# A change to a kernel

A Trainium2 kernel in raw Bass for eight cores. Each change is traced through the code before it is run; then its result is given, and at the end why.

## The inputs

From the reference program:

~~~python
D_MODEL = 1024
BATCH = 4
SEQ = 8192
DEPTH = 1
RET_HEADS = 4
RET_DK = 128
RET_DV = 256
RET_CHUNK = 128
SWA_HEADS = 8
SWA_KV_HEADS = 2
SWA_DH = 64
WINDOW = 128
D_FF = 4 * D_MODEL
EPS = 1e-6
RET_QK = RET_HEADS * RET_DK
RET_V = RET_HEADS * RET_DV
SWA_Q = SWA_HEADS * SWA_DH
SWA_KV = SWA_KV_HEADS * SWA_DH
IN_SPLITS = (RET_QK, RET_QK, RET_V, RET_V, SWA_Q, SWA_KV, SWA_KV, D_MODEL, D_MODEL)
D_IN = sum(IN_SPLITS)
SPLIT_IDX = tuple(int(i) for i in np.cumsum(IN_SPLITS)[:-1])
def setup_inputs(seed: int = 0) -> dict:
    key = jax.random.key(seed)
    ks = jax.random.split(key, 13)
    f32 = jnp.float32
    def dense(k, fan_in, fan_out):
        return jax.random.normal(k, (DEPTH, fan_in, fan_out), f32) * (fan_in ** -0.5)
    def gain(k):
        return 1.0 + 0.02 * jax.random.normal(k, (DEPTH, D_MODEL), f32)
    return {
        "x": jax.random.normal(ks[0], (BATCH, SEQ, D_MODEL), f32),
        "pre_mix_norm": gain(ks[1]),
        "w_in": dense(ks[2], D_MODEL, D_IN),
        "w_ret_out": dense(ks[3], RET_V, D_MODEL),
        "w_swa_out": dense(ks[4], SWA_Q, D_MODEL),
        "w_out": dense(ks[5], D_MODEL, D_MODEL),
        "sinks": 0.5 * jax.random.normal(ks[6], (DEPTH, SWA_HEADS), f32),
        "post_mix_norm": gain(ks[7]),
        "pre_mlp_norm": gain(ks[8]),
        "w_up": dense(ks[9], D_MODEL, D_FF),
        "w_down": dense(ks[10], D_FF, D_MODEL),
        "post_mlp_norm": gain(ks[11]),
    }
~~~

## The kernel

This version passes the check below. Parts that the changes do not touch are left out, as marked.

~~~python
import numpy as np
import ml_dtypes
import concourse.bass as bass
import concourse.mybir as mybir
from concourse.bass_utils import run_bass_kernel_spmd
F32 = mybir.dt.float32
BF16 = mybir.dt.bfloat16
ALU = mybir.AluOpType
AF = mybir.ActivationFunctionType
# ... lines 10 to 16 stand in the diff
QR, KR, VR, GR, QS, KS, VS = 0, 512, 1024, 2048, 3072, 3584, 3712
def _consts(first_half):
    H = 4
    C = 128
    lg = np.log(1.0 - np.exp2(-5.0 - np.arange(H, dtype=np.float64)))
    i = np.arange(C, dtype=np.float64)
    dk = 128.0 ** -0.5
    diff = i[None, :] - i[:, None]
    DT = np.zeros((C, H, C))
    for h in range(H):
        DT[:, h, :] = np.where(diff >= 0, np.exp(lg[h] * np.where(diff >= 0, diff, 0.0)), 0.0) * dk
    GQ = np.zeros((C, H, C))
    for h in range(H):
        GQ[:, h, :] = np.exp(lg[h] * (i + 1.0))[None, :]
    KD = np.zeros((C, H, C))
    for h in range(H):
        KD[:, h, :] = (np.exp(lg[h] * (C - 1.0 - i)) * dk)[:, None]
    cd = [float(np.exp(lg[h] * C)) for h in range(H)]
    Hq = 8
    slopes = np.exp2(-8.0 / Hq * np.arange(1, Hq + 1, dtype=np.float64))
    E = np.zeros((2, 2, C, 4, C))
    for g in range(2):
        for r in range(4):
            sl = slopes[g * 4 + r]
            dist = i[None, :] - i[:, None]
            E[g, 1, :, r, :] = np.where(dist >= 0, np.exp(-sl * np.where(dist >= 0, dist, 0.0)), 0.0)
            dist = i[None, :] + 128.0 - i[:, None]
            E[g, 0, :, r, :] = np.where(dist < 128, np.exp(-sl * np.where(dist < 128, dist, 0.0)), 0.0)
# ... lines 45 to 50 stand in the diff
        c_gq=GQ.reshape(C, 512).astype(np.float32),
        c_kd=KD.reshape(C, 512).astype(np.float32),
# ... lines 53 to 58 stand in the diff
        self.nc = nc
        self.off = 16384 + 256
        self.n = 0
    def __call__(self, shape, dtype, name):
        nb = 4 if dtype == F32 else 2
        for s in shape[1:]:
            nb *= s
        t = self.nc.alloc_sbuf_tensor_at("%s_%d" % (name, self.n), list(shape), dtype, offset=self.off)
        self.n += 1
        self.off += (nb + 31) // 32 * 32
        assert self.off <= 229376, ("SBUF overflow", self.off)
        return t
    def ring(self, n, shape, dtype, name):
        return [self(shape, dtype, name) for _ in range(n)]
def build():
    nc = bass.Bass("TRN2", target_bir_lowering=False)
    _, cd = _consts(True)
    Tn = NT * 128
# ... lines 77 to 83 stand in the diff
    w_o_d = din("w_out", [D, D])
    w_up_d = din("w_up", [D, 4096])
    w_dn_d = din("w_down", [4096, D])
    g_pre_d = din("pre_mix_norm", [1, D])
    g_pm_d = din("post_mix_norm", [1, D])
    g_pl_d = din("pre_mlp_norm", [1, D])
    g_pml_d = din("post_mlp_norm", [1, D])
    sinks_d = din("sinks", [1, 8])
    c_dt_d = din("c_dt", [128, 512])
    c_gq_d = din("c_gq", [128, 512])
# ... lines 94 to 99 stand in the diff
    retT_d = nc.dram_tensor("retT_s", [NT, 128, 8 * 128], BF16, kind="Internal").ap()
    swaT_d = nc.dram_tensor("swaT_s", [NT, 128, 4 * 128], BF16, kind="Internal").ap()
    sem = nc.alloc_semaphore
    bank = [nc.alloc_psum_tensor("bank%d" % i, [128, 512], F32) for i in range(8)]
    bankh = [b[:].bitcast(BF16) for b in bank]
    sb = Sb(nc)
    ident = sb([128, 128], BF16, "ident")
    epst = sb([128, 1], F32, "eps")
    junk = sb([128, 1024], BF16, "junk")
    base = sb.off
    winA = sb([128, 8, 3840], BF16, "winA")
    gpre = sb([128, D], F32, "gpre")
    c_dt = sb([128, 512], F32, "c_dt")
    c_gq = sb([128, 512], F32, "c_gq")
    c_kd = sb([128, 512], F32, "c_kd")
    c_e = sb([128, 2048], F32, "c_e")
    c_e0 = sb([128, 1024], F32, "c_e0")
# ... lines 117 to 127 stand in the diff
    qsT = sb.ring(2, [128, 4, 128], BF16, "qsT")
    ksT = sb.ring(3, [128, 128], BF16, "ksT")
    vs = sb.ring(3, [128, 128], BF16, "vs")
    kdec = sb.ring(2, [128, 512], BF16, "kdec")
# ... lines 132 to 135 left out
    ret = sb.ring(2, [128, 1024], BF16, "ret")
    retT = sb.ring(2, [128, 8, 128], BF16, "retT")
    es = sb.ring(2, [128, 512], F32, "es")
    pT = sb.ring(4, [128, 512], BF16, "pT")
    dn = sb.ring(2, [128, 512], F32, "dn")
    dn2 = sb.ring(2, [128, 512], F32, "dn2")
    swaT = sb.ring(2, [128, 512], BF16, "swaT")
    gst = sb.ring(2, [128, 4, 6], F32, "gnst")
    gmv = sb.ring(2, [128, 4, 2], F32, "gnmv")
    grs = sb.ring(2, [128, 4], F32, "gnrs")
# ... lines 146 to 151 stand in the diff
    wg = sb([128, 8, 2048], BF16, "wg")
    wo = sb([128, 8, 1024], BF16, "wo")
    gpm = sb([128, D], F32, "gpm")
    xTg = sb.ring(2, [128, 8, 512], BF16, "xTg")
# ... lines 156 to 162 left out
    xres = sb.ring(3, [128, D], F32, "xres")
    xo = sb.ring(2, [128, D], F32, "xo")
    bss = sb.ring(4, [128, 4], F32, "bss")
    brs = sb.ring(4, [128, 4], F32, "brs")
    sb.off = base
    wup = sb([128, 8, 4096], BF16, "wup")
    wdn = sb([128, 32, 1024], BF16, "wdn")
    gpl = sb([128, D], F32, "gpl")
    gpml = sb([128, D], F32, "gpml")
    cxin = sb.ring(2, [128, D], F32, "cxin")
    cxs = sb.ring(2, [128, D], BF16, "cxs")
    cxT = sb.ring(2, [128, 8, 256], BF16, "cxT")
    rr = sb.ring(2, [128, 256], F32, "rr")
    uT = sb([128, 32, 256], BF16, "uT")
    cxres = sb.ring(2, [128, D], F32, "cxres")
    cxo = sb.ring(2, [128, D], F32, "cxo")
    css = sb.ring(4, [128, 4], F32, "css")
# ... lines 180 to 185 stand in the diff
    ld_xin = [sem("ld_xin%d" % i) for i in range(4)]
    po_init = sem("po_init")
    ac_sk8 = sem("ac_sk8")
    ve_sink = sem("ve_sink")
    ac_ss, ac_rs, ve_rc, ve_xs = sem("ac_ss"), sem("ac_rs"), sem("ve_rc"), sem("ve_xs")
    pe_tr, ac_xT = sem("pe_tr"), sem("ac_xT")
    pe_qr, pe_kr, pe_qs, pe_ksvs, pe_krt, pe_v, pe_g = [sem("pe_" + n) for n in ("qr", "kr", "qs", "ksvs", "krt", "v", "g")]
    ac_qr, ve_qd, ve_kr, ac_qs, ve_ks, ve_vs, ve_kd, ac_v, ve_v, ac_g = [
        sem(n) for n in ("ac_qr", "ve_qd", "ve_kr", "ac_qs", "ve_ks", "ve_vs", "ve_kd", "ac_v", "ve_v", "ac_g")]
    pe_rs, ve_pt, pe_ss, ac_es, po_p = sem("pe_rs"), sem("ve_pt"), sem("pe_ss"), sem("ac_es"), sem("po_p")
    pe_o, ve_bs, ve_ba, ac_gr, ve_g1, ve_g2, ac_on, ve_ret = [
        sem(n) for n in ("pe_o", "ve_bs", "ve_ba", "ac_gr", "ve_g1", "ve_g2", "ac_on", "ve_ret")]
    pe_kv, ve_S, ac_sb = sem("pe_kv"), sem("ve_S"), sem("ac_sb")
    pe_sw, ve_dn, ve_d2, ve_sw = sem("pe_sw"), sem("ve_dn"), sem("ve_d2"), sem("ve_sw")
    pe_rt, ve_rT = sem("pe_rt"), sem("ve_rT")
    st_swaT = [sem("st_swaT%d" % i) for i in range(2)]
    st_xT = [sem("st_xT%d" % i) for i in range(3)]
    st_retT = [sem("st_retT%d" % i) for i in range(2)]
    ld_wro, ld_wso, ld_wg, ld_wo, ld_gpm = [sem("ld_" + n) for n in ("wro", "wso", "wg", "wo", "gpm")]
    ld_bx = [sem("ld_bx%d" % i) for i in range(2)]
    ld_br = [sem("ld_br%d" % i) for i in range(2)]
    ld_bs = [sem("ld_bs%d" % i) for i in range(2)]
    ld_xres = [sem("ld_xres%d" % i) for i in range(3)]
    st_x1 = [sem("st_x1_%d" % i) for i in range(2)]
    pe_yr, pe_ys, pe_gr, pe_gs, pe_z = sem("pe_yr"), sem("pe_ys"), sem("pe_gr"), sem("pe_gs"), sem("pe_z")
    ac_sgr, ac_sgs, ve_t1, ve_t2, po_m = sem("ac_sgr"), sem("ac_sgs"), sem("ve_t1"), sem("ve_t2"), sem("po_m")
    ac_bs, ve_bsum, ac_brs, ve_brc, ve_xo, po_xo = [
        sem(n) for n in ("ac_bs", "ve_bsum", "ac_brs", "ve_brc", "ve_xo", "po_xo")]
    ld_wup = [sem("ld_wup%d" % i) for i in range(4)]
    ld_wdn = [sem("ld_wdn%d" % i) for i in range(4)]
    ld_gc = sem("ld_gc")
    ld_cx = [sem("ld_cx%d" % i) for i in range(2)]
    ld_cr = [sem("ld_cr%d" % i) for i in range(2)]
    st_out = [sem("st_out%d" % i) for i in range(2)]
    ac_css, ac_crs, ve_crc, ve_cxs, pe_ctr, ac_cxT = [
        sem(n) for n in ("ac_css", "ac_crs", "ve_crc", "ve_cxs", "pe_ctr", "ac_cxT")]
    pe_up, ac_rr, po_u, pe_dn = sem("pe_up"), sem("ac_rr"), sem("po_u"), sem("pe_dn")
    ac_ds, ve_dsum, ac_drs, ve_drc, ve_co, po_co = [
        sem(n) for n in ("ac_ds", "ve_dsum", "ac_drs", "ve_drc", "ve_co", "po_co")]
# ... lines 225 to 236 left out
    def after_second(e):
        e.wait_ge(pe_z, 2 * NT)
        e.wait_ge(ac_brs, NT)
        e.wait_ge(ve_xo, 2 * NT)
# ... lines 241 to 249 stand in the diff
                                   identity=ident[:])
            ins.then_inc(done, 1)
        def tr(i):
            pe.wait_ge(ve_xs, i + 1)
            if i >= 1:
                pe.wait_ge(ac_xT, i)
            if i - 1 >= NP:
                pe.wait_ge(ve_qd, i - NP)
            transposes(5, xs[i % 2], pe_tr)
        def tok(i, c0, n, b, off, done):
            for k in range(8):
                ins = pe.matmul(bank[b][:, off:off + n], lhsT=xT[i % 3][:, k, :], rhs=winA[:, k, c0:c0 + n],
                                start=(k == 0), stop=(k == 7))
            if done is not None:
                ins.then_inc(done, 1)
        def feat(i, c0, nt, b, done):
            for t in range(nt):
                for k in range(8):
                    ins = pe.matmul(bank[b][:, t * 128:(t + 1) * 128], lhsT=winA[:, k, c0 + t * 128:c0 + (t + 1) * 128],
                                    rhs=xT[i % 3][:, k, :], start=(k == 0), stop=(k == 7))
            if done is not None:
                ins.then_inc(done, 1)
        def proj(i):
            c = i - NP
            pe.wait_ge(ac_xT, i + 1)
            if c >= 0:
                pe.wait_ge(ld_qr, 16 * 8)
# ... lines 277 to 283 left out
                feat(i, KR, 4, 6, pe_kr)
                pe.wait_ge(ld_qs, 16 * 32)
                pe.wait_ge(ve_vs, c + 1)
                feat(i, QS, 4, 7, pe_qs)
            if c >= -1:
                pe.wait_ge(ld_ksvs, 16 * 8)
# ... lines 290 to 293 left out
            pe.wait_ge(ld_kr, 16 * 8)
# ... lines 295 to 298 left out
            tok(i, KR, 512, 0, 0, pe_krt)
            pe.wait_ge(ld_vr, 16 * 8)
# ... lines 301 to 304 left out
            tok(i, VR, 512, 1, 0, pe_v)
            if c >= 1:
                pe.wait_ge(ac_es, 4 * (c - 1) + 2)
            elif i >= 2:
                pe.wait_ge(ve_S, 4 * (i - 2) + 2)
            elif i == 1:
                pe.wait_ge(ve_v, 1)
            tok(i, VR + 512, 512, 2, 0, pe_v)
            if c >= 0:
# ... lines 314 to 321 stand in the diff
                tok(i, GR + 512, 512, 4, 0, pe_g)
        def scores(c):
            pe.wait_ge(ve_kr, c + 1)
# ... lines 325 to 327 left out
            else:
                pe.wait_ge(ve_kd, NP + 1)
            for h in range(4):
                ins = pe.matmul(bank[0][:, h * 128:(h + 1) * 128], lhsT=krT[c % 2][:, h, :], rhs=qrT[c % 2][:, h, :],
                                start=True, stop=True)
            ins.then_inc(pe_rs, 1)
            pe.wait_ge(ac_qs, c + 1)
            pe.wait_ge(ve_ks, c + 2)
            for j in range(4):
                g, blk = divmod(j, 2)
                if j == 0:
                    if c >= 1:
                        pe.wait_ge(ac_on, 4 * (c - 1) + 4)
                    else:
                        pe.wait_ge(ac_v, NP + 1)
                elif j == 1:
                    pe.wait_ge(ve_S, 4 * (c + NP - 1) + 2)
                elif j == 2:
                    pe.wait_ge(ve_S, 4 * (c + NP - 1) + 4)
# ... lines 347 to 354 left out
        def o_gn(c):
            i = c + NP
# ... lines 357 to 361 left out
            for h in range(4):
# ... lines 363 to 371 left out
                ins = pe.matmul(dst, lhsT=qdT[c % 2][:, h, :], rhs=Sbf[c % 2][:, h * 256:(h + 1) * 256],
                                start=False, stop=True)
                if h % 2 == 1:
                    ins.then_inc(pe_o, 1)
        def kv(i):
# ... lines 377 to 379 left out
            for h in range(4):
                if h == 0:
                    if i + 1 < NI:
                        pe.wait_ge(ve_v, i + 2)
                    if i >= NP:
                        pe.wait_ge(ac_es, 4 * (i - NP) + 2)
                if h == 2:
                    if i + 1 >= NP and i + 1 < NI:
                        pe.wait_ge(ac_g, 2 * (i + 1 - NP) + 1)
                    if i >= NP:
                        pe.wait_ge(ac_es, 4 * (i - NP) + 3)
                    if i >= 1:
                        pe.wait_ge(ve_S, 4 * (i - 1) + 4)
                ins = pe.matmul(bank[2 + h // 2][:, (h % 2) * 256:(h % 2 + 1) * 256],
                                lhsT=kdec[i % 2][:, h * 128:(h + 1) * 128], rhs=v[i % 2][:, h * 256:(h + 1) * 256],
                                start=True, stop=True)
                if h % 2 == 1:
                    ins.then_inc(pe_kv, 1)
        def swaout(c):
# ... lines 399 to 402 left out
            if c + NP + 2 < NI:
                pe.wait_ge(ac_xT, c + NP + 3)
            elif c + NP + 1 < NI:
# ... lines 406 to 408 left out
            for g in range(2):
# ... lines 410 to 412 left out
                for blk in range(2):
                    ins = pe.matmul(bank[5][g * 64:(g + 1) * 64, :], lhsT=ones64[:], rhs=pT[g * 2 + blk][:],
                                    start=(blk == 0), stop=(blk == 1))
            ins.then_inc(pe_sw, 1)
        def ret_tr(c):
            pe.wait_ge(ve_ret, c + 1)
            if c + 2 < NT:
                pe.wait_ge(ve_kr, c + 3)
            else:
                pe.wait_ge(ve_rT, c)
            transposes(6, ret[c % 2], pe_rt)
        tr(0)
        proj(0)
        tr(1)
        for i in range(NI):
            c = i - NP
            if c >= 0:
                scores(c)
            if i + 1 < NI:
                proj(i + 1)
            if i + 2 < NI:
                tr(i + 2)
# ... lines 435 to 438 left out
                if c >= 1:
                    ret_tr(c - 1)
            else:
# ... lines 442 to 448 stand in the diff
            act.wait_ge(ld_xin[i % 4], 16 * (i // 4 + 1))
            if i >= 2:
                act.wait_ge(pe_tr, i - 1)
            act.activation(out=xs[i % 2][:], in_=xin[i % 4][:], func=AF.Square,
                           accum_out=fss[i % 4][:, 0:1]).then_inc(ac_ss, 1)
            act.wait_ge(ac_ss, i + 1)
            act.activation(out=frs[i % 4][:, 0:1], in_=fss[i % 4][:, 0:1], func=AF.Sqrt, scale=1.0 / D,
                           bias=epst[:, 0:1]).then_inc(ac_rs, 1)
        def tr(i):
            act.wait_ge(pe_tr, i + 1)
            c = i - NP
            if c >= 3:
                act.wait_ge(pe_g, 2 * (c - 3) + 2)
            elif i >= 3:
                act.wait_ge(pe_v, 2 * (i - 3) + 2)
            if c >= 3:
                act.wait_ge(st_xT[c % 3], 16 * (c // 3))
            act.copy(out=xT[i % 3][:], in_=bankh[5][:, 0:1024].rearrange("p (k t) -> p k t", k=8)).then_inc(ac_xT, 1)
        def proj(i):
            c = i - NP
            if c >= 0:
# ... lines 470 to 472 left out
                act.copy(out=qrT[c % 2][:].rearrange("p h t -> p (h t)"), in_=bank[5][:]).then_inc(ac_qr, 1)
# ... lines 474 to 476 left out
                act.copy(out=qsT[c % 2][:].rearrange("p h t -> p (h t)"), in_=bank[7][:]).then_inc(ac_qs, 1)
# ... lines 478 to 480 left out
            act.copy(out=v[i % 2][:, 0:512], in_=bank[1][:]).then_inc(ac_v, 1)
# ... lines 482 to 488 left out
        def scores(c):
            for j in range(4):
# ... lines 491 to 493 left out
                act.activation(out=es[j % 2][:], in_=bank[1 + j][:], func=AF.Exp, scale=0.125).then_inc(ac_es, 1)
        def o_gn(c):
            act.wait_ge(ve_ba, 4 * c + 4)
            act.activation(out=grs[c % 2][:], in_=gmv[c % 2][:, :, 1], func=AF.Sqrt,
                           bias=epst[:, 0:1]).then_inc(ac_gr, 1)
# ... lines 499 to 501 left out
            for h in range(4):
                act.activation(out=on[c % 2][:, h * 256:(h + 1) * 256],
                               in_=bank[h // 2][:, (h % 2) * 256:(h % 2 + 1) * 256], func=AF.Identity,
                               bias=gnb[c % 2][:, h:h + 1], scale=grs[c % 2][:, h:h + 1]).then_inc(ac_on, 1)
        def state(i):
            c = i - NP
            act.wait_ge(ve_S, 4 * i + 4)
            if c >= 1:
                act.wait_ge(pe_o, 2 * c)
            act.copy(out=Sbf[(c + 1) % 2][:], in_=S[:]).then_inc(ac_sb, 1)
        norm(0)
        norm(1)
        tr(0)
        proj(0)
        tr(1)
        for i in range(NI):
            c = i - NP
            if i + 2 < NI:
                norm(i + 2)
            if c >= 0:
# ... lines 522 to 524 left out
            if i + 2 < NI:
                tr(i + 2)
# ... lines 527 to 530 left out
    def dve_first(dve):
        dve.wait_ge(ac_sk8, 1)
        for g in range(2):
            for r in range(4):
# ... lines 535 to 542 stand in the diff
            dve.wait_ge(ve_rc, i + 1)
            dve.scalar_tensor_tensor(out=xs[i % 2][:], in0=xin[i % 4][:], scalar=frs[i % 4][:, 1:2], in1=gpre[:],
                                     op0=ALU.mult, op1=ALU.mult).then_inc(ve_xs, 1)
        def proj(i):
            c = i - NP
            if c >= 0:
# ... lines 549 to 551 left out
                dve.tensor_tensor(out=qdT[c % 2][:].rearrange("p h t -> p (h t)"), in0=bank[5][:], in1=c_gq[:],
                                  op=ALU.mult).then_inc(ve_qd, 1)
# ... lines 554 to 567 left out
            dve.tensor_tensor(out=kdec[i % 2][:], in0=bank[0][:], in1=c_kd[:], op=ALU.mult).then_inc(ve_kd, 1)
            dve.wait_ge(pe_v, 2 * i + 2)
            dve.tensor_copy(out=v[i % 2][:, 512:1024], in_=bank[2][:]).then_inc(ve_v, 1)
        def scores(c):
# ... lines 572 to 574 left out
            dve.tensor_tensor(out=PT[c % 2][:].rearrange("p h t -> p (h t)"), in0=bank[0][:], in1=c_dt[:],
                              op=ALU.mult).then_inc(ve_pt, 1)
        def o_gn(c):
            st, mv, rsd, nb = gst[c % 2], gmv[c % 2], grs[c % 2], gnb[c % 2]
# ... lines 579 to 586 left out
            dve.reciprocal(out=rsd[:], in_=rsd[:]).then_inc(ve_g1, 1)
            dve.wait_ge(ve_g1, c + 1)
            dve.wait_ge(ve_ba, 4 * c + 4)
            dve.scalar_tensor_tensor(out=nb[:], in0=mv[:, :, 0], scalar=-1.0, in1=rsd[:], op0=ALU.mult,
                                     op1=ALU.mult).then_inc(ve_g2, 1)
# ... lines 592 to 595 left out
            dve.tensor_tensor(out=ret[c % 2][:], in0=on[c % 2][:], in1=sg[c % 2][:], op=ALU.mult).then_inc(ve_ret, 1)
        def state(i):
            c = i - NP
            for h in range(4):
# ... lines 600 to 605 stand in the diff
                                         in1=bank[2 + h // 2][:, (h % 2) * 256:(h % 2 + 1) * 256], op0=ALU.mult,
                                         op1=ALU.add).then_inc(ve_S, 1)
        def swaout(c):
            dve.wait_ge(pe_sw, c + 1)
# ... lines 610 to 612 left out
            dve.tensor_tensor(out=dn[c % 2][:], in0=bank[5][:], in1=sinkc[:], op=ALU.add).then_inc(ve_dn, 1)
            dve.wait_ge(ve_dn, c + 1)
            dve.reciprocal(out=dn2[c % 2][:], in_=dn[c % 2][:]).then_inc(ve_d2, 1)
# ... lines 616 to 618 left out
            dve.tensor_tensor(out=swaT[c % 2][:], in0=bank[4][:], in1=dn2[c % 2][:], op=ALU.mult).then_inc(ve_sw, 1)
        def ret_tr(c):
            dve.wait_ge(pe_rt, c + 1)
            if c >= 2:
                dve.wait_ge(st_retT[c % 2], 16 * (c // 2))
            dve.tensor_copy(out=retT[c % 2][:], in_=bankh[6][:, 0:1024].rearrange("p (k t) -> p k t", k=8)
                            ).then_inc(ve_rT, 1)
        norm(0)
        norm(1)
        proj(0)
        for i in range(NI):
            c = i - NP
            if i + 2 < NI:
                norm(i + 2)
            if c >= 0:
                scores(c)
# ... lines 635 to 638 left out
            state(i)
            if c >= 0:
                swaout(c)
                if c >= 1:
# ... lines 643 to 663 stand in the diff
                pool.wait_ge(ac_es, 4 * c + j + 1)
                if c >= 1:
                    pool.wait_ge(pe_sw, c)
                if blk == 0 and c == 0:
                    ec = c_e0[:, g * 512:(g + 1) * 512]
                else:
# ... lines 670 to 681 stand in the diff
        def stores(i):
            c = i - NP
            if c >= 0:
                sp.wait_ge(ve_sw, c + 1)
                sp.dma_start(out=swaT_d[c], in_=swaT[c % 2][:]).then_inc(st_swaT[c % 2], 16)
                sp.wait_ge(ac_xT, i + 1)
                sp.dma_start(out=xT_d[c], in_=xT[i % 3][:].rearrange("p k t -> p (k t)")).then_inc(st_xT[c % 3], 16)
                if c >= 1:
                    sp.wait_ge(ve_rT, c)
                    sp.dma_start(out=retT_d[c - 1], in_=retT[(c - 1) % 2][:].rearrange("p k t -> p (k t)")
                                 ).then_inc(st_retT[(c - 1) % 2], 16)
        for i in range(3):
            load(i)
        for i in range(NI):
            if i >= 1:
                stores(i - 1)
            if i + 3 < NI:
                load(i + 3)
        stores(NI - 1)
        sp.wait_ge(ve_rT, NT)
        c = NT - 1
        sp.dma_start(out=retT_d[c], in_=retT[c % 2][:].rearrange("p k t -> p (k t)")).then_inc(st_retT[c % 2], 16)
    def pe_second(pe):
# ... lines 705 to 708 left out
        def merge(g, dt):
# ... lines 710 to 721 left out
            for k in range(8):
                ins = pe.matmul(bank[b][:], lhsT=wro[:, k, dsl], rhs=retTg[r][:, k, :], start=(k == 0), stop=(k == 7))
            ins.then_inc(pe_yr, 1)
            if dt == 0:
                pe.wait_ge(ld_bs[r], 16 * 4 * (g // 2 + 1))
            for k in range(4):
                ins = pe.matmul(bank[b + 1][:], lhsT=wso[:, k, dsl], rhs=swaTg[r][:, k, :], start=(k == 0), stop=(k == 3))
            ins.then_inc(pe_ys, 1)
            if dt == 0:
                pe.wait_ge(ld_bx[r], 16 * 4 * (g // 2 + 1))
            for k in range(8):
                ins = pe.matmul(bank[b + 2][:], lhsT=wg[:, k, dsl], rhs=xTg[r][:, k, :], start=(k == 0), stop=(k == 7))
            ins.then_inc(pe_gr, 1)
            for k in range(8):
                ins = pe.matmul(bank[b + 3][:], lhsT=wg[:, k, dsl2], rhs=xTg[r][:, k, :], start=(k == 0), stop=(k == 7))
            ins.then_inc(pe_gs, 1)
        def out(g):
            for cc in range(4):
# ... lines 740 to 746 left out
                for ct in range(2):
                    for half in range(2):
                        pe.wait_ge(po_m, 8 * g + half * 4 + 4)
                        for dt in range(half * 4, half * 4 + 4):
                            ins = pe.matmul(bank[2 * cc + ct][:], lhsT=mT[g % 2][:, dt, cc * 128:(cc + 1) * 128],
                                            rhs=wo[:, dt, ct * 512:(ct + 1) * 512], start=(dt == 0), stop=(dt == 7))
                    ins.then_inc(pe_z, 1)
# ... lines 754 to 763 left out
    def post_act(act, c, b0, b1, ssr, rsr, full, sqs, sumd, rsd):
        ss, rs = ssr[c % 4], rsr[c % 4]
        for hf, b in ((0, b0), (1, b1)):
            act.wait_ge(full, 2 * c + hf + 1)
            act.activation(out=junk[:, hf * 512:(hf + 1) * 512], in_=bank[b][:], func=AF.Square,
                           accum_out=ss[:, hf:hf + 1]).then_inc(sqs, 1)
        act.wait_ge(sumd, c + 1)
        act.activation(out=rs[:, 0:1], in_=ss[:, 2:3], func=AF.Sqrt, scale=1.0 / D, bias=epst[:, 0:1]).then_inc(rsd, 1)
    def post_dve(dve, c, b0, b1, ssr, rsr, gam, xot, sqs, sumd, rsd, rcd, xod):
        ss, rs = ssr[c % 4], rsr[c % 4]
        dve.wait_ge(sqs, 2 * c + 2)
        dve.tensor_tensor(out=ss[:, 2:3], in0=ss[:, 0:1], in1=ss[:, 1:2], op=ALU.add).then_inc(sumd, 1)
        dve.wait_ge(rsd, c + 1)
        dve.reciprocal(out=rs[:, 1:2], in_=rs[:, 0:1]).then_inc(rcd, 1)
        dve.wait_ge(rcd, c + 1)
        for hf, b in ((0, b0), (1, b1)):
            dve.scalar_tensor_tensor(out=xot[:, hf * 512:(hf + 1) * 512], in0=bank[b][:], scalar=rs[:, 1:2],
                                     in1=gam[:, hf * 512:(hf + 1) * 512], op0=ALU.mult, op1=ALU.mult).then_inc(xod, 1)
# ... lines 782 to 805 left out
    def dve_second(dve):
        after_first(dve)
        dve.wait_ge(ld_gpm, 16)
        def merge(g, dt):
# ... lines 810 to 815 left out
            dve.tensor_tensor(out=t1[dt % 2][:], in0=bank[b][:], in1=sgr[dt % 2][:], op=ALU.mult).then_inc(ve_t1, 1)
# ... lines 817 to 872 left out
        sp.dma_start(out=gpm[:], in_=g_pm_d[0:1, :].partition_broadcast(128)).then_inc(ld_gpm, 16)
# ... lines 874 to 900 left out
    def pe_third(pe):
        after_second(pe)
        def prep(g):
            for cc in range(2):
# ... lines 905 to 908 left out
                for k in range(8):
                    ins = pe.transpose(out=bankh[3][:, k * 128:(k + 1) * 128], in_=cxs[c % 2][:, k * 128:(k + 1) * 128],
                                       identity=ident[:])
                ins.then_inc(pe_ctr, 1)
        def up(g, f0, f1):
            pe.wait_ge(ac_cxT, 2 * g + 2)
            for ft in range(f0, f1):
                n = 32 * g + ft
                if g == 0 and ft % 8 == 0:
                    pe.wait_ge(ld_wup[ft // 8], 16 * 8)
                if n >= 3:
                    pe.wait_ge(ac_rr, n - 2)
                for k in range(8):
                    ins = pe.matmul(bank[n % 3][:, 0:256], lhsT=wup[:, k, ft * 128:(ft + 1) * 128],
                                    rhs=cxT[g % 2][:, k, :], start=(k == 0), stop=(k == 7))
                ins.then_inc(pe_up, 1)
        def down(g):
            for cc in range(2):
# ... lines 927 to 929 left out
                for ct in range(2):
                    for q in range(4):
# ... lines 932 to 934 left out
                        for ff in range(8 * q, 8 * q + 8):
                            ins = pe.matmul(bank[4 + 2 * cc + ct][:], lhsT=uT[:, ff, cc * 128:(cc + 1) * 128],
                                            rhs=wdn[:, ff, ct * 512:(ct + 1) * 512], start=(ff == 0), stop=(ff == 31))
                    ins.then_inc(pe_dn, 1)
# ... lines 939 to 945 left out
    def act_third(act):
        after_second(act)
        def prep_in(g):
            for cc in range(2):
# ... lines 950 to 953 left out
                act.activation(out=cxs[c % 2][:], in_=cxin[c % 2][:], func=AF.Square,
                               accum_out=css[c % 4][:, 0:1]).then_inc(ac_css, 1)
                act.wait_ge(ac_css, c + 1)
                act.activation(out=crs[c % 4][:, 0:1], in_=css[c % 4][:, 0:1], func=AF.Sqrt, scale=1.0 / D,
                               bias=epst[:, 0:1]).then_inc(ac_crs, 1)
# ... lines 959 to 961 left out
                act.copy(out=cxT[g % 2][:, :, cc * 128:(cc + 1) * 128],
                         in_=bankh[3][:, 0:1024].rearrange("p (k t) -> p k t", k=8)).then_inc(ac_cxT, 1)
        def up(g, f0, f1):
            for ft in range(f0, f1):
                n = 32 * g + ft
# ... lines 967 to 978 left out
    def dve_third(dve):
        after_second(dve)
        dve.wait_ge(ld_gc, 32)
        def prep(g):
            for cc in range(2):
                c = 2 * g + cc
                dve.wait_ge(ac_crs, c + 1)
                dve.reciprocal(out=crs[c % 4][:, 1:2], in_=crs[c % 4][:, 0:1]).then_inc(ve_crc, 1)
                dve.wait_ge(ve_crc, c + 1)
                dve.scalar_tensor_tensor(out=cxs[c % 2][:], in0=cxin[c % 2][:], scalar=crs[c % 4][:, 1:2], in1=gpl[:],
                                         op0=ALU.mult, op1=ALU.mult).then_inc(ve_cxs, 1)
# ... lines 990 to 998 left out
    def pool_third(pool):
# ... lines 1000 to 1008 left out
        for g in range(NGC):
            for ft in range(32):
                n = 32 * g + ft
                pool.wait_ge(ac_rr, n + 1)
                if g >= 1 and ft == 0:
                    pool.wait_ge(pe_dn, 4 * g)
                pool.tensor_tensor(out=uT[:, ft, :], in0=rr[n % 2][:], in1=rr[n % 2][:], op=ALU.mult).then_inc(po_u, 1)
            for cc in range(2):
# ... lines 1017 to 1019 left out
                pool.tensor_tensor(out=cxo[c % 2][:], in0=cxo[c % 2][:], in1=cxres[c % 2][:],
                                   op=ALU.add).then_inc(po_co, 1)
    def sp_third(sp):
        after_second(sp)
        sp.dma_start(out=gpl[:], in_=g_pl_d[0:1, :].partition_broadcast(128)).then_inc(ld_gc, 16)
        sp.dma_start(out=gpml[:], in_=g_pml_d[0:1, :].partition_broadcast(128)).then_inc(ld_gc, 16)
        def cx_load(c):
            if c >= 2:
                sp.wait_ge(ve_cxs, c - 1)
            sp.dma_start(out=cxin[c % 2][:], in_=out_d[c * 128:(c + 1) * 128, :]).then_inc(ld_cx[c % 2], 16)
        def cr_load(c):
            if c >= 2:
                sp.wait_ge(po_co, c - 1)
            sp.dma_start(out=cxres[c % 2][:], in_=out_d[c * 128:(c + 1) * 128, :]).then_inc(ld_cr[c % 2], 16)
        cx_load(0)
        cx_load(1)
        for g in range(NGC):
# ... lines 1037 to 1041 left out
            for cc in range(2):
                c = 2 * g + cc
                sp.wait_ge(po_co, c + 1)
                sp.wait_ge(ld_cx[c % 2], 16 * (c // 2 + 1))
                sp.dma_start(out=out_d[c * 128:(c + 1) * 128, :], in_=cxo[c % 2][:]).then_inc(st_out[c % 2], 16)
        for i in range(2):
            sp.wait_ge(st_out[i], 16 * (NT // 2))
# ... lines 1049 to 1074 stand in the diff
    return nc
_W_KEYS = ("w_in", "w_ret_out", "w_swa_out", "w_out", "w_up", "w_down", "pre_mix_norm", "post_mix_norm",
           "pre_mlp_norm", "post_mlp_norm", "sinks")
def make_in_maps(inputs, ncores):
    x = np.asarray(inputs["x"], dtype=np.float32)
    B, Tseq, _ = x.shape
    per_seq = Tseq // (NT * 128)
    assert B * per_seq == ncores
    w = {}
    for k in _W_KEYS:
        a = np.asarray(inputs[k], dtype=np.float32)
        w[k] = np.ascontiguousarray(a[0] if a.ndim == 3 else a.reshape(1, -1))
    cfirst, _ = _consts(True)
    cother, _ = _consts(False)
    maps = []
    for c in range(ncores):
        b, h = divmod(c, per_seq)
        t0 = h * NT * 128
# ... lines 1093 to 1101 stand in the diff
def kernel(x, pre_mix_norm, w_in, w_ret_out, w_swa_out, w_out, sinks, post_mix_norm, pre_mlp_norm, w_up, w_down,
           post_mlp_norm):
    inputs = dict(x=x, pre_mix_norm=pre_mix_norm, w_in=w_in, w_ret_out=w_ret_out, w_swa_out=w_swa_out, w_out=w_out,
                  sinks=sinks, post_mix_norm=post_mix_norm, pre_mlp_norm=pre_mlp_norm, w_up=w_up, w_down=w_down,
# ... lines 1106 to 1110 left out
    B, Tseq, _ = np.asarray(x).shape
    out = np.empty((B, Tseq, D), np.float32)
# ... lines 1113 to 1117 left out
~~~

## The check

Each version is built for the chip and then run in the instruction-level simulator with its race detector on. The run must end, and the outputs must be finite and agree with the reference within bounds. A version can fail by a data race, a semaphore race, a deadlock, NaN or inf, wrong values, a read of memory that it has not written, or a refusal by the build. The simulator fills memory that was never written with NaN and refuses most reads of bytes that still belong to an earlier tile.

## Change 1, to the kernel above

~~~diff
--- before.py
+++ after.py
@@ -10,7 +10,9 @@
 D = 1024
 EPS = 1e-6
 NT = 32
-NP = 32
+NP = 1
+NX = 31
+NGX = (NX + 3) // 4
 NI = NT + NP
 NG = NT // 4
 NGC = NT // 2
@@ -45,6 +47,8 @@
     E0 = E[:, 0].copy()
     if first_half:
         E0[:] = 0.0
+    j = np.arange(NX * C, dtype=np.float64)
+    PD = np.exp(lg[None, :] * (NX * C - 1.0 - j)[:, None]) * dk
     ident = np.eye(128, dtype=np.float32).astype(ml_dtypes.bfloat16)
     return dict(
         c_dt=DT.reshape(C, 512).astype(np.float32),
@@ -53,6 +57,7 @@
         c_e=np.ascontiguousarray(E.transpose(2, 0, 1, 3, 4)).reshape(C, 4 * 512).astype(np.float32),
         c_e0=np.ascontiguousarray(E0.transpose(1, 0, 2, 3)).reshape(C, 2 * 512).astype(np.float32),
         c_ident=ident,
+        c_pd=np.ascontiguousarray(PD.reshape(NX, C, H).transpose(1, 0, 2)).reshape(C, NX * H).astype(np.float32),
     ), cd
 class Sb:
     def __init__(self, nc):
@@ -77,7 +82,7 @@
     def din(name, shape, dt=F32):
         return nc.dram_tensor(name, list(shape), dt, kind="ExternalInput").ap()
     x_d = din("x", [Tn, D])
-    xp_d = din("xprev", [NP * 128, D])
+    xp_d = din("xprev", [(NX + NP) * 128, D])
     w_in_d = din("w_in", [D, 5888])
     w_ro_d = din("w_ret_out", [1024, D])
     w_so_d = din("w_swa_out", [512, D])
@@ -94,6 +99,7 @@
     c_kd_d = din("c_kd", [128, 512])
     c_e_d = din("c_e", [128, 2048])
     c_e0_d = din("c_e0", [128, 1024])
+    c_pd_d = din("c_pd", [128, NX * 4])
     c_id_d = din("c_ident", [128, 128], BF16)
     out_d = nc.dram_tensor("out", [Tn, D], F32, kind="ExternalOutput").ap()
     xT_d = nc.dram_tensor("xT_s", [NT, 128, 8 * 128], BF16, kind="Internal").ap()
@@ -117,11 +123,11 @@
     ones64 = sb([128, 64], BF16, "ones64")
     sinkc = sb([128, 512], F32, "sinkc")
     sk8 = sb([128, 8], F32, "sk8")
-    S = sb([128, 1024], F32, "S")
-    Sbf = sb.ring(2, [128, 1024], BF16, "Sbf")
     xin = sb.ring(4, [128, D], F32, "xin")
     xs = sb.ring(2, [128, D], BF16, "xs")
     xT = sb.ring(3, [128, 8, 128], BF16, "xT")
+    S = sb([128, 1024], F32, "S")
+    shared = sb.off
     qrT = sb.ring(2, [128, 4, 128], BF16, "qrT")
     qdT = sb.ring(2, [128, 4, 128], BF16, "qdT")
     krT = sb.ring(2, [128, 4, 128], BF16, "krT")
@@ -146,6 +152,19 @@
     gnb = sb.ring(2, [128, 4], F32, "gnnb")
     fss = sb.ring(4, [128, 4], F32, "fss")
     frs = sb.ring(4, [128, 4], F32, "frs")
+    Sbf = sb.ring(2, [128, 1024], BF16, "Sbf")
+    sb.off = shared
+    nt = sb([128, 8, 512], F32, "nt")
+    xb = sb.ring(6, [128, 2, D], BF16, "xb")
+    wk = sb([128, 8, 512], BF16, "wk")
+    pxT = sb.ring(2, [128, 8, 128], BF16, "pxT")
+    pkd = sb.ring(8, [128, 512], BF16, "pkd")
+    wkf = sb([128, 8, 512], F32, "wkf")
+    sb.off -= 16384
+    ntb = sb([128, 8, 512], BF16, "ntb")
+    gT = sb([128, 8], F32, "gT")
+    c_pd = sb([128, NX * 4], F32, "c_pd")
+    pss = sb.ring(4, [128, 8], F32, "pss")
     sb.off = base
     wro = sb([128, 8, 1024], BF16, "wro")
     wso = sb([128, 4, 1024], BF16, "wso")
@@ -180,6 +199,12 @@
     crs = sb.ring(4, [128, 4], F32, "crs")
     dss = sb.ring(4, [128, 4], F32, "dss")
     drs = sb.ring(4, [128, 4], F32, "drs")
+    ld_ident, ld_gT, ld_wkf = sem("ld_ident"), sem("ld_gT"), sem("ld_wkf")
+    ld_xp = [sem("ld_xp%d" % i) for i in range(6)]
+    ve_wk, pe_ptr, ac_pxT, ac_pss, ve_pms, ve_pr2, ve_prd = [
+        sem(n) for n in ("ve_wk", "pe_ptr", "ac_pxT", "ac_pss", "ve_pms", "ve_pr2", "ve_prd")]
+    pe_pk, ve_pkd, pe_pn, ve_pn, ac_nb, pe_pS, ve_S0 = [
+        sem(n) for n in ("pe_pk", "ve_pkd", "pe_pn", "ve_pn", "ac_nb", "pe_pS", "ve_S0")]
     ld_const = sem("ld_const")
     ld_sk8 = sem("ld_sk8")
     ld_kr, ld_vr, ld_ksvs, ld_qr, ld_gr, ld_qs = [sem("ld_w_" + n) for n in ("kr", "vr", "ksvs", "qr", "gr", "qs")]
@@ -241,9 +266,162 @@
         e.wait_ge(po_xo, NT)
         for i in range(2):
             e.wait_ge(st_x1[i], 16 * (NT // 2))
+    def pe_prefix(pe):
+        pe.wait_ge(ld_ident, 16)
+        def tr(i):
+            pe.wait_ge(ld_xp[i // 2 % 6], 16 * (i // 12 + 1))
+            if i >= 2:
+                pe.wait_ge(ac_pxT, i - 1)
+            for k in range(8):
+                ins = pe.transpose(out=bankh[i % 2][:, k * 128:(k + 1) * 128],
+                                   in_=xb[i // 2 % 6][:, i % 2, k * 128:(k + 1) * 128], identity=ident[:])
+            ins.then_inc(pe_ptr, 1)
+        def keys(i):
+            pe.wait_ge(ac_pxT, i + 1)
+            if i == 0:
+                pe.wait_ge(ve_wk, 8)
+            if i >= 2:
+                pe.wait_ge(ve_pkd, i - 1)
+            for k in range(8):
+                ins = pe.matmul(bank[2 + i % 2][:], lhsT=pxT[i % 2][:, k, :], rhs=wk[:, k, :],
+                                start=(k == 0), stop=(k == 7))
+            ins.then_inc(pe_pk, 1)
+        def outer(gi, ft):
+            n = 8 * gi + ft
+            pe.wait_ge(ve_pkd, min(4 * gi + 4, NX))
+            if n >= 4:
+                pe.wait_ge(ve_pn, n - 3)
+            for i in range(4 * gi, min(4 * gi + 4, NX)):
+                ins = pe.matmul(bank[4 + n % 4][:], lhsT=xb[i // 2 % 6][:, i % 2, ft * 128:(ft + 1) * 128],
+                                rhs=pkd[i % 8][:], start=(i == 4 * gi), stop=(i == min(4 * gi + 3, NX - 1)))
+            ins.then_inc(pe_pn, 1)
+        tr(0)
+        tr(1)
+        for i in range(NX):
+            keys(i)
+            if i + 2 < NX:
+                tr(i + 2)
+            if i >= 4:
+                outer(i // 4 - 1, 2 * (i % 4))
+                outer(i // 4 - 1, 2 * (i % 4) + 1)
+        done = 8 * (NX // 4 - 1) + 2 * (NX % 4)
+        for n in range(done, 8 * NGX):
+            outer(n // 8, n % 8)
+        pe.wait_ge(ld_vr, 16 * 8)
+        pe.wait_ge(ve_pkd, NX)
+        for ft in range(8):
+            pe.wait_ge(ac_nb, ft + 1)
+            for h in range(4):
+                ins = pe.matmul(bank[h][:, 0:256], lhsT=ntb[:, ft, h * 128:(h + 1) * 128],
+                                rhs=winA[:, ft, VR + h * 256:VR + (h + 1) * 256], start=(ft == 0), stop=(ft == 7))
+        ins.then_inc(pe_pS, 1)
+    def act_prefix(act):
+        for i in range(NX):
+            act.wait_ge(ld_xp[i // 2 % 6], 16 * (i // 12 + 1))
+            if i >= 1:
+                act.wait_ge(ac_pss, i)
+            if i >= 4:
+                act.wait_ge(ve_prd, i - 3)
+            act.activation(out=junk[:], in_=xb[i // 2 % 6][:, i % 2, :], func=AF.Square,
+                           accum_out=pss[i % 4][:, 0:1]).then_inc(ac_pss, 1)
+            act.wait_ge(pe_ptr, i + 1)
+            if i >= 2:
+                act.wait_ge(pe_pk, i - 1)
+            act.copy(out=pxT[i % 2][:], in_=bankh[i % 2][:, 0:1024].rearrange("p (k t) -> p k t", k=8)
+                     ).then_inc(ac_pxT, 1)
+        for ft in range(8):
+            act.wait_ge(ve_pn, 8 * (NGX - 1) + ft + 1)
+            act.activation(out=ntb[:, ft, :], in_=nt[:, ft, :], func=AF.Copy, scale=gT[:, ft:ft + 1]).then_inc(ac_nb, 1)
+    def dve_prefix(dve):
+        dve.wait_ge(ld_wkf, 16 * 8)
+        dve.wait_ge(ld_gT, 32)
+        for k in range(8):
+            dve.tensor_scalar(out=wk[:, k, :], in0=wkf[:, k, :], scalar1=gT[:, k:k + 1], scalar2=None,
+                              op0=ALU.mult).then_inc(ve_wk, 1)
+        def keys(i):
+            ss = pss[i % 4]
+            dve.wait_ge(ac_pss, i + 1)
+            if i >= 4:
+                dve.wait_ge(ve_pkd, i - 3)
+            dve.tensor_scalar(out=ss[:, 1:2], in0=ss[:, 0:1], scalar1=1.0 / D, scalar2=EPS, op0=ALU.mult,
+                              op1=ALU.add).then_inc(ve_pms, 1)
+            dve.wait_ge(ve_pms, i + 1)
+            dve.reciprocal(out=ss[:, 2:3], in_=ss[:, 1:2]).then_inc(ve_pr2, 1)
+            dve.wait_ge(ve_pr2, i + 1)
+            dve.tensor_scalar(out=ss[:, 4:8], in0=c_pd[:, 4 * i:4 * i + 4], scalar1=ss[:, 2:3], scalar2=None,
+                              op0=ALU.mult).then_inc(ve_prd, 1)
+            dve.wait_ge(ve_prd, i + 1)
+            dve.wait_ge(pe_pk, i + 1)
+            if i >= 8:
+                dve.wait_ge(pe_pn, 8 * (i // 4 - 1))
+            dve.tensor_tensor(out=pkd[i % 8][:].rearrange("p (h d) -> p h d", h=4),
+                              in0=bank[2 + i % 2][:].rearrange("p (h d) -> p h d", h=4),
+                              in1=ss[:, 4:8].unsqueeze(2).to_broadcast([128, 4, 128]), op=ALU.mult).then_inc(ve_pkd, 1)
+        def outer(gi, ft):
+            n = 8 * gi + ft
+            dve.wait_ge(pe_pn, n + 1)
+            if gi == 0:
+                dve.tensor_copy(out=nt[:, ft, :], in_=bank[4 + n % 4][:]).then_inc(ve_pn, 1)
+            else:
+                dve.wait_ge(ve_pn, n - 7)
+                dve.tensor_tensor(out=nt[:, ft, :], in0=bank[4 + n % 4][:], in1=nt[:, ft, :], op=ALU.add
+                                  ).then_inc(ve_pn, 1)
+        for i in range(NX):
+            keys(i)
+            if i >= 4:
+                outer(i // 4 - 1, 2 * (i % 4))
+                outer(i // 4 - 1, 2 * (i % 4) + 1)
+        done = 8 * (NX // 4 - 1) + 2 * (NX % 4)
+        for n in range(done, 8 * NGX):
+            outer(n // 8, n % 8)
+        dve.wait_ge(pe_pS, 1)
+        for h in range(4):
+            dve.tensor_copy(out=S[:, h * 256:(h + 1) * 256], in_=bank[h][:, 0:256]).then_inc(ve_S0, 1)
+    def pool_prefix(pool):
+        pool.memset(epst[:], EPS).then_inc(po_init, 1)
+        def load(p):
+            if p >= 6:
+                pool.wait_ge(pe_pn, 8 * ((p - 6) // 2 + 1))
+                pool.wait_ge(pe_ptr, min(2 * (p - 6) + 2, NX))
+                pool.wait_ge(ac_pss, min(2 * (p - 6) + 2, NX))
+            n = min(2, NX - 2 * p)
+            pool.dma_start(out=xb[p % 6][:, 0:n, :],
+                           in_=xp_d[p * 256:p * 256 + n * 128, :].rearrange("(c p) d -> p c d", p=128)
+                           ).then_inc(ld_xp[p % 6], 16)
+        def weights(w, c0, c1):
+            for k in range(8):
+                pool.dma_start(out=winA[:, k, c0:c1], in_=w_in_d[k * 128:(k + 1) * 128, c0:c1]).then_inc(w, 16)
+        for p in range(6):
+            load(p)
+        weights(ld_vr, 1024, 2048)
+        load(6)
+        weights(ld_kr, 512, 1024)
+        load(7)
+        weights(ld_ksvs, 3584, 3840)
+        load(8)
+        weights(ld_qr, 0, 512)
+        load(9)
+        for k in range(8):
+            for t4 in range(4):
+                pool.dma_start(
+                    out=winA[:, k, 3072 + t4 * 128:3072 + (t4 + 1) * 128].rearrange("p (g d) -> p g d", g=2, d=64),
+                    in_=w_in_d[k * 128:(k + 1) * 128, 3072:3584].rearrange("p (g t d) -> p t g d", g=2, t=4, d=64)[:, t4]
+                ).then_inc(ld_qs, 16)
+            if k == 3:
+                load(10)
+        load(11)
+        weights(ld_gr, 2048, 3072)
+        for p in range(12, (NX + 1) // 2):
+            load(p)
+    def sp_prefix(sp):
+        sp.dma_start(out=ident[:], in_=c_id_d[:, :]).then_inc(ld_ident, 16)
+        sp.dma_start(out=gT[:], in_=g_pre_d[0:1, :].rearrange("o (k p) -> p (o k)", p=128)).then_inc(ld_gT, 16)
+        sp.dma_start(out=c_pd[:], in_=c_pd_d[:, :]).then_inc(ld_gT, 16)
+        for k in range(8):
+            sp.dma_start(out=wkf[:, k, :], in_=w_in_d[k * 128:(k + 1) * 128, KR:KR + 512]).then_inc(ld_wkf, 16)
     def pe_first(pe):
-        pe.wait_ge(ld_const, 16 * 7)
-        pe.wait_ge(po_init, 4)
+        pe.wait_ge(ld_const, 16 * 6)
+        pe.wait_ge(po_init, 2)
         def transposes(b, src, done):
             for k in range(8):
                 ins = pe.transpose(out=bankh[b][:, k * 128:(k + 1) * 128], in_=src[:, k * 128:(k + 1) * 128],
@@ -314,8 +492,6 @@
                 pe.wait_ge(ld_gr, 16 * 8)
                 if c >= 1:
                     pe.wait_ge(ac_es, 4 * (c - 1) + 3)
-                else:
-                    pe.wait_ge(ve_S, 4 * (i - 2) + 4)
                 tok(i, GR, 512, 3, 0, pe_g)
                 if c >= 1:
                     pe.wait_ge(ac_es, 4 * (c - 1) + 4)
@@ -442,7 +618,7 @@
                 kv(i)
         ret_tr(NT - 1)
     def act_first(act):
-        act.wait_ge(po_init, 4)
+        act.wait_ge(po_init, 2)
         act.wait_ge(ld_sk8, 16)
         act.activation(out=sk8[:], in_=sk8[:], func=AF.Exp).then_inc(ac_sk8, 1)
         def norm(i):
@@ -535,8 +711,8 @@
                 dve.tensor_copy(out=sinkc[g * 64:(g + 1) * 64, r * 128:(r + 1) * 128],
                                 in_=sk8[g * 64:(g + 1) * 64, g * 4 + r:g * 4 + r + 1].to_broadcast([64, 128])
                                 ).then_inc(ve_sink, 1)
-        dve.wait_ge(ld_const, 16 * 7)
-        dve.wait_ge(po_init, 4)
+        dve.wait_ge(ld_const, 16 * 6)
+        dve.wait_ge(po_init, 2)
         def norm(i):
             dve.wait_ge(ac_rs, i + 1)
             dve.reciprocal(out=frs[i % 4][:, 1:2], in_=frs[i % 4][:, 0:1]).then_inc(ve_rc, 1)
@@ -600,6 +776,8 @@
                 dve.wait_ge(pe_kv, 2 * i + h // 2 + 1)
                 if i >= 1:
                     dve.wait_ge(ve_S, 4 * (i - 1) + h + 1)
+                else:
+                    dve.wait_ge(ve_S0, h + 1)
                 if c >= 0:
                     dve.wait_ge(ac_sb, c + 1)
                 dve.scalar_tensor_tensor(out=S[:, h * 256:(h + 1) * 256], in0=S[:, h * 256:(h + 1) * 256], scalar=cd[h],
@@ -643,21 +821,8 @@
                     ret_tr(c - 1)
         ret_tr(NT - 1)
     def pool_first(pool):
-        pool.memset(epst[:], EPS).then_inc(po_init, 1)
-        for (s, c0, c1) in ((ld_kr, 512, 1024), (ld_vr, 1024, 2048), (ld_ksvs, 3584, 3840), (ld_qr, 0, 512),
-                            (ld_gr, 2048, 3072)):
-            for k in range(8):
-                pool.dma_start(out=winA[:, k, c0:c1], in_=w_in_d[k * 128:(k + 1) * 128, c0:c1]).then_inc(s, 16)
-        for k in range(8):
-            for t4 in range(4):
-                pool.dma_start(
-                    out=winA[:, k, 3072 + t4 * 128:3072 + (t4 + 1) * 128].rearrange("p (g d) -> p g d", g=2, d=64),
-                    in_=w_in_d[k * 128:(k + 1) * 128, 3072:3584].rearrange("p (g t d) -> p t g d", g=2, t=4, d=64)[:, t4]
-                ).then_inc(ld_qs, 16)
         pool.memset(ones64[:], 1.0).then_inc(po_init, 1)
-        pool.memset(S[:], 0.0).then_inc(po_init, 1)
-        pool.memset(Sbf[0][:], 0.0).then_inc(po_init, 1)
-        pool.wait_ge(ld_const, 16 * 7)
+        pool.wait_ge(ld_const, 16 * 6)
         for c in range(NT):
             for j in range(4):
                 g, blk = divmod(j, 2)
@@ -670,12 +835,12 @@
                     ec = c_e[:, j * 512:(j + 1) * 512]
                 pool.tensor_tensor(out=pT[j][:], in0=es[j % 2][:], in1=ec, op=ALU.mult).then_inc(po_p, 1)
     def sp_first(sp):
-        for t_, d_ in ((c_dt, c_dt_d), (c_gq, c_gq_d), (c_kd, c_kd_d), (c_e, c_e_d), (c_e0, c_e0_d), (ident, c_id_d)):
+        for t_, d_ in ((c_dt, c_dt_d), (c_gq, c_gq_d), (c_kd, c_kd_d), (c_e, c_e_d), (c_e0, c_e0_d)):
             sp.dma_start(out=t_[:], in_=d_[:, :]).then_inc(ld_const, 16)
         sp.dma_start(out=gpre[:], in_=g_pre_d[0:1, :].partition_broadcast(128)).then_inc(ld_const, 16)
         sp.dma_start(out=sk8[:], in_=sinks_d[0:1, :].partition_broadcast(128)).then_inc(ld_sk8, 16)
         def load(i):
-            src = xp_d[i * 128:(i + 1) * 128, :] if i < NP else x_d[(i - NP) * 128:(i - NP + 1) * 128, :]
+            src = xp_d[(NX + i) * 128:(NX + i + 1) * 128, :] if i < NP else x_d[(i - NP) * 128:(i - NP + 1) * 128, :]
             if i >= 4:
                 sp.wait_ge(ve_xs, i - 3)
             sp.dma_start(out=xin[i % 4][:], in_=src).then_inc(ld_xin[i % 4], 16)
@@ -1049,26 +1214,31 @@
     with nc.Block() as block:
         @block.tensor
         def _(pe):
+            pe_prefix(pe)
             pe_first(pe)
             pe_second(pe)
             pe_third(pe)
         @block.scalar
         def _(act):
+            act_prefix(act)
             act_first(act)
             act_second(act)
             act_third(act)
         @block.vector
         def _(dve):
+            dve_prefix(dve)
             dve_first(dve)
             dve_second(dve)
             dve_third(dve)
         @block.gpsimd
         def _(pool):
+            pool_prefix(pool)
             pool_first(pool)
             pool_second(pool)
             pool_third(pool)
         @block.sync
         def _(sp):
+            sp_prefix(sp)
             sp_first(sp)
             sp_second(sp)
             sp_third(sp)
@@ -1093,9 +1263,9 @@
         m = dict(w)
         m["x"] = np.ascontiguousarray(x[b, t0:t0 + NT * 128])
         if h == 0:
-            m["xprev"] = np.zeros((NP * 128, D), np.float32)
+            m["xprev"] = np.zeros(((NX + NP) * 128, D), np.float32)
         else:
-            m["xprev"] = np.ascontiguousarray(x[b, t0 - NP * 128:t0])
+            m["xprev"] = np.ascontiguousarray(x[b, t0 - (NX + NP) * 128:t0])
         m.update(cfirst if h == 0 else cother)
         maps.append(m)
     return maps
~~~

### Trace

1. Hunks in order.
- Constants: `NP` goes 32→1, `NX = 31`, `NGX = 34 // 4 = 8`. A table `c_pd` [128, 124] is added.
- DRAM: `xprev` keeps 32 blocks; `c_pd_d` is new.
- SBUF: `S` moves ahead of a mark `shared`, `Sbf` moves to the end of phase one. A prefix layout (`nt`, `xb`, `wk`, `pxT`, `pkd`, `wkf`, `ntb`, `gT`, `c_pd`, `pss`) starts again at `shared`, with `sb.off -= 16384` after `wkf`.
- 23 semaphores are added.
- Five prefix functions use banks 0–7.
- `ld_const` target goes 7→6, `po_init` 4→2; one `ve_S` wait is removed in `proj`; a `ve_S0` wait is added in `state`.
- `pool_first` loses the weight loads and the memsets of `S` and `Sbf[0]`; `sp_first` loses `ident`; `load` takes block `NX + i`; the block body and input maps follow.

2. Counts. `sp_first` now issues five tables plus `gpre`, so `ld_const` reaches 96 = 16 * 6. `po_init` gets one increment from `epst` and one from `ones64`, so 2. `ident` now has `ld_ident`, on which `pe_prefix` waits with 16. The printed semaphore lists sum to roughly 150, below the 256 on the core, of which some are reserved. These agree.

3. Loop arithmetic for PE and DVE. `outer(i // 4 - 1, ...)` runs for i = 4..30: groups 0–5 complete at i = 27, then i = 28, 29, 30 give group 6, ft 0..5, so 54 calls. `done = 8 * 6 + 2 * 3 = 54`, and the tail covers n = 54..63. Group 7 uses blocks 28..30 with `start` at 28 and `stop` at 30. Both engines use the same order.

4. Does the Pool loading order deadlock? `load(6)` waits `pe_pn >= 8`; group 0 runs at i = 4..7 and transposes reach block 9, pair 4, which is preloaded. `load(8)` waits 16; group 1 ends at i = 11, when transposes reach block 13, pair 6, already issued. `load(12)` waits 32; group 3 ends at i = 19, transposing block 21, pair 10. `load(15)` waits 8 * (9 // 2 + 1) = 40, group 4, whose latest need is pair 12. No cycle appears.

5. Slot reuse in `pkd`: block 8 waits `pe_pn >= 8`, which is group 0 complete, and `pss` reuse at i = 4 waits `ve_prd >= 1` on ACT and `ve_pkd >= 1` on DVE. Bank reuse: `outer` waits `ve_pn >= n - 3`, four banks; `keys` waits `ve_pkd >= i - 1`, two banks. Each is held by its own counter.

6. Prefix addresses, in bytes per partition from `shared`:
- `nt` 8 * 512 * 4 = 16384: 0–16384
- `xb` 6 * 4096: to 40960
- `wk` 8192: to 49152
- `pxT` 2 * 2048: to 53248
- `pkd` 8 * 1024: to 61440
- `wkf` 16384: 61440–77824
- `sb.off -= 16384` returns to 61440
- `ntb` 8192: 61440–69632
- `gT` 32: 69632–69664
- `c_pd` 496 bytes, padded to 512: 69664–70176
- `pss` 4 * 32: 70176–70304

The rewind is 16384 but `ntb` as bf16 uses only 8192. `gT`, `c_pd` and `pss` therefore lie inside `wkf`, not behind it. Row k of `wkf` is 2048 bytes, so k = 4 spans 69632–71680 and holds all three.

7. Who writes those bytes, and when? `sp_prefix` issues
`sp.dma_start(out=gT[:], ...)`, then `sp.dma_start(out=c_pd[:], ...)`, then for k = 0..7 `sp.dma_start(out=wkf[:, k, :], ...)`. There is no `sp.wait_ge` in the function. The k = 4 transfer writes 69632–71680 on all 128 partitions, which covers every byte of `gT` and `c_pd`. Could the common SP queue order them? The Trainium skill's DMA page says that two DMAs through the same engine or queue are not ordered in their writes, and that only a wait on the first one's completion semaphore orders them. `ld_gT` is waited on only by DVE. So two DMA writes to one region are unordered, from the first instructions of the kernel.

8. The same overlap with ACT: `act.activation(out=junk[:], ..., accum_out=pss[i % 4][:, 0:1])` for i = 0 waits only on `ld_xp[0]`. It writes 70176, inside `wkf` k = 4. Neither `ld_wkf` nor `ve_wk` orders it against the k = 4 load or against the DVE read `in0=wkf[:, k, :]` for k = 4. This is a second unordered pair.

9. Values as a consequence: if the `wkf` load lands last, `scalar1=gT[:, k:k + 1]` takes weights instead of gains, and `c_pd` holds weights as decay factors. If `gT` lands last, part of the key weights is wrong. Either way some operand is spoiled, so even a lucky order gives wrong numbers on cores whose `xprev` is non-zero. That comes after the race.

10. `ntb` over `wkf` k = 0..3: ACT writes `ntb` after `ve_pn >= 57`, which DVE raises after all its `wk` products. That deliberate alias closes.

11. `S` handover: DVE copies banks 0–3 into `S` and increments `ve_S0`; `state(0)` waits `ve_S0 >= h + 1`. `Sbf[0]`'s first write would come from `act.state` with c = -1, giving `Sbf[0]`, though the call sits in lines left out.

12. ACT's `norm(0)` writes `fss`/`frs`, which lie in the shared region while PE may still read `ntb`. Their exact offset depends on allocations left out, so no claim rests on it.

13. Operands: Pool DMAs cast fp32 to bf16, which the DMA page assigns to GpSimd; the sync loads do not cast. The gT load is element-strided, slow but not stated as illegal. DVE takes at most one PSUM tensor input in each new instruction.

14. Weighing: the overlap of `gT`/`c_pd` with `wkf[:, 4, :]` follows from bytes alone and exists on every schedule, before any compute. The accesses are unordered DMA writes, with the `pss` overlap beside them. With a race detector on, the forecast is a data race; wrong values would be the second reading, and a build refusal is less likely.

Verdict before the run: it fails with a data race (chance of passing: 3 in 100).

### Result

The version was refused by the build.

~~~text
ValueError: Your last dimension for pre_mix_norm ap.ap=[[1, 128], [128, 8]] isn't contiguous! This results in O(n) DMAs for 1 element each. Fix or silence with `dma_start(..., allow_slow_non_contiguous=True)` or `with nc.allow_non_contiguous_dma(reason=...)`, which add [1, 1] padding
  line 1278, in kernel: nc = build()
  line 1239, in build: @block.sync
  line 1241, in _: sp_prefix(sp)
  line 418, in sp_prefix: sp.dma_start(out=gT[:], in_=g_pre_d[0:1, :].rearrange("o (k p) -> p (o k)", p=128)).then_inc(ld_gT, 16)
~~~

## Trying a fix

The build refuses line 418, the new `gT` load in `sp_prefix`. `gT[p, k]` needs gain `k * 128 + p`, so the rearranged `g_pre_d` has `ap=[[1, 128], [128, 8]]`: 128 partitions of step 1, then a last dimension of 8 elements of step 128, each its own transfer. The repair must supply the same table with contiguous rows. Transposing it once in `make_in_maps`, beside the other tables, does this without silencing the refusal or adding engine work. Steps 6 to 8 hold a second fault: after `sb.off -= 16384`, `ntb` takes only 8192 bytes, so `gT`, `c_pd` and `pss` lie in row 4 of `wkf`. Another 8192 after `ntb` places them behind `wkf`.

~~~diff
--- before.py
+++ after.py
@@ -101,4 +101,5 @@
     c_e0_d = din("c_e0", [128, 1024])
     c_pd_d = din("c_pd", [128, NX * 4])
+    c_gt_d = din("c_gt", [128, 8])
     c_id_d = din("c_ident", [128, 128], BF16)
     out_d = nc.dram_tensor("out", [Tn, D], F32, kind="ExternalOutput").ap()
@@ -163,4 +164,5 @@
     sb.off -= 16384
     ntb = sb([128, 8, 512], BF16, "ntb")
+    sb.off += 8192
     gT = sb([128, 8], F32, "gT")
     c_pd = sb([128, NX * 4], F32, "c_pd")
@@ -416,5 +418,5 @@
     def sp_prefix(sp):
         sp.dma_start(out=ident[:], in_=c_id_d[:, :]).then_inc(ld_ident, 16)
-        sp.dma_start(out=gT[:], in_=g_pre_d[0:1, :].rearrange("o (k p) -> p (o k)", p=128)).then_inc(ld_gT, 16)
+        sp.dma_start(out=gT[:], in_=c_gt_d[:, :]).then_inc(ld_gT, 16)
         sp.dma_start(out=c_pd[:], in_=c_pd_d[:, :]).then_inc(ld_gT, 16)
         for k in range(8):
@@ -1255,4 +1257,5 @@
         a = np.asarray(inputs[k], dtype=np.float32)
         w[k] = np.ascontiguousarray(a[0] if a.ndim == 3 else a.reshape(1, -1))
+    w["c_gt"] = np.ascontiguousarray(w["pre_mix_norm"].reshape(8, 128).T)
     cfirst, _ = _consts(True)
     cother, _ = _consts(False)
~~~

The new source has eight adjacent floats per partition, and `ld_gT` still reaches 32. `shared` is 135872, so the prefix layout now ends at 135872 + 78496 = 214368, below 229376. `ntb` still reuses only rows 0 to 3 of `wkf`, after DVE has read them. The remaining risks are another build refusal, such as the `unsqueeze` broadcast or `AF.Copy` with a tensor scale, and a left-out wait in phase one that does not suit `NP = 1`. Passing is likelier than not. Chance of passing: 72 in 100.

The patched version failed with a data race.

~~~text
RaceCondition: Single-core race (core 0)
WRITE(frs_75_118) without proper synchronization with prior op READ(ntb_100_143) which is PE instruction #745, but this WRITE is only synchronized with PE instructions through #744.
Prior Instruction I-1213 :  PE Matmult out=[dt.float32@bank0_set:[[512, 128], [1, 256]]] in=[dt.bfloat16@winA_3_46_set+1024:[[30720, 128], [1, 256]], dt.bfloat16@ntb_100_143_set:[[4096, 128], [1, 128]]] start_tensor_calc=True stop_tensor_calc=False tile_size=(128, 128) tile_position=(0, 0) 
Current Instruction I-19402 : ACT Activation out=[dt.float32@frs_75_118_set:[[4, 128], [1, 1]]] in=[dt.float32@fss_71_114_set:[[4, 128], [1, 1]], dt.float32@eps_1_44_set:[[1, 128], [1, 1]], 0.0009765625, 0] func=ActivationFunctionType.Sqrt  update:S[ac_rs]++1
Prior Instruction Traceback:
  File
~~~

### A second try, on top of the first

The build now succeeds and the first message is gone; it hid a race that step 12 left open. PE instruction #745 is the first `ft = 0`, `h = 0` matmul, with `winA` as rhs and `ntb` as `lhsT`. ACT's last prefix wait is `ve_pn >= 64`. That covers PE through its last `outer` matmul, #744, but none of the matmuls that read `ntb`. ACT then enters `act_first`, and its `Sqrt` in `norm` writes `frs`, whose bytes alias `ntb`. The new prefix layout with `act_prefix` ahead of `act_first` set this off. ACT must wait for PE's last `ntb` read, which `pe_pS` signals. One wait at the end of `act_prefix` covers all of ACT's later writes, including `Sbf`. DVE already waits for it, and Pool writes `pT` only after `ac_es`.

~~~diff
--- before.py
+++ after.py
@@ -335,4 +335,5 @@
             act.wait_ge(ve_pn, 8 * (NGX - 1) + ft + 1)
             act.activation(out=ntb[:, ft, :], in_=nt[:, ft, :], func=AF.Copy, scale=gT[:, ft:ft + 1]).then_inc(ac_nb, 1)
+        act.wait_ge(pe_pS, 1)
     def dve_prefix(dve):
         dve.wait_ge(ld_wkf, 16 * 8)
~~~

PE raises `pe_pS` on its last `ntb` matmul, which needs only `ac_nb >= 8` and the weights, so the new wait closes no cycle. It adds no increment and changes no count. DVE and SP already reach phase one safely, and ACT's writes to `fss`, `frs`, `qrT` and `Sbf` now follow every prefix read. The remaining risk is a left-out bank wait or a phase-boundary wait written for `NP = 32`, which this race may have hidden. Chance of passing: 77 in 100.

The patched version passed the check.

The passed run confirms the contiguous `gT` source and the wait on `pe_pS`; no run tested `sb.off += 8192` alone, and the patched version was not run on a chip. The patch cures the fault. It gives up overlap of ACT's first `norm` calls with PE's `ntb` matmuls; allocating `fss` and `frs` before `shared` might keep it. "Needs only `ac_nb >= 8` and the weights" omits `pe.wait_ge(ve_pkd, NX)`, already met by then.

## Why change 1 failed

The deciding rule comes from the message: in raw Bass the builder refuses a DMA whose last dimension is not contiguous, unless the call or an enclosing `nc.allow_non_contiguous_dma` allows it. The Trainium skill's DMA page gives the reason: such a dimension costs one descriptor per element. Before the change the gains were loaded only as whole rows through `partition_broadcast(128)`, and nothing aliased phase one's buffers within phase one.

The race that the first patched version met has its own rule: an engine that reuses bytes must be ordered after their last reader, and a count that does not depend on the end of that read does not cover it.

On a chip. The build refuses this version, so no program exists and nothing reaches a chip.

The trace in hindsight. Step 13 went wrong. It reached the right line and found the strided `gT` load, then closed it with "slow but not stated as illegal". It took a missing prohibition as permission by the builder. Writing out step and count per dim, and noting that the call carries no allowance, would have shown this operand as the one most open to a refusal.

Step 14 then ranked "a build refusal is less likely" below a race, although a build check comes before every access.

Step 12 named `fss`/`frs` against PE's read of `ntb`, and the reported pair, `frs` against `ntb`, is among these; it then let no claim rest on them. The exact offset was not needed to ask for an order: the waits in `act_prefix` end at `ve_pn`, which DVE raises after PE's `outer` matmuls and which does not depend on any `ntb` matmul. The second run reported this race.

The overlap in steps 6 to 8 is real by the printed arithmetic, and nothing orders the writers. No run showed its detection, since the first try removed it together with the refusal. In the patched version `sb.off += 8192` puts `gT` at 77824 from `shared`, the end of `wkf`.

To carry over. When a change to a raw Bass kernel adds a DMA with a rearranged source, write out its step and count per dim; if the last dim isn't contiguous, as with step 128 here, and neither the call nor an enclosing block allows it, expect this builder to refuse it before any race matters. When a change lays two phases over the same bytes, check that each engine's first write to those bytes in the later phase is ordered after their last read or write in the earlier one.
